# A change to a kernel

A Trainium2 kernel in raw Bass. Each change is traced through the code before it is run; then its result is given, and at the end why.

## The inputs

From the reference program:

~~~python
D_MODEL = 1024
BATCH = 1
SEQ = 512
DEPTH = 1
EPS = 1e-6
CONV_WIDTH = 4
N_BRANCHES = 3
GMLP_WIDTH = D_MODEL
GMLP_GROUPS = 8
GMLP_GROUP_DIM = GMLP_WIDTH // GMLP_GROUPS
GMLP_CHUNK = 128
LRU_WIDTH = D_MODEL
LRU_HEADS = 8
LRU_HEAD_DIM = LRU_WIDTH // LRU_HEADS
LRU_C = 8.0
SSD_WIDTH = D_MODEL
SSD_HEAD_DIM = 64
SSD_HEADS = SSD_WIDTH // SSD_HEAD_DIM
SSD_GROUPS = 4
SSD_HEADS_PER_GROUP = SSD_HEADS // SSD_GROUPS
SSD_STATE = 128
SSD_CHUNK = 128
SSD_CONV_DIM = SSD_WIDTH + 2 * SSD_GROUPS * SSD_STATE
MLP_HIDDEN = 4 * D_MODEL
GMLP_IN = 2 * GMLP_WIDTH
LRU_IN = 2 * LRU_WIDTH
SSD_IN = SSD_WIDTH + SSD_CONV_DIM + SSD_HEADS
GATE_IN = N_BRANCHES * D_MODEL
D_IN = GMLP_IN + LRU_IN + SSD_IN + GATE_IN
SPLIT_POINTS = (GMLP_IN,
                GMLP_IN + LRU_IN,
                GMLP_IN + LRU_IN + SSD_WIDTH,
                GMLP_IN + LRU_IN + SSD_WIDTH + SSD_CONV_DIM,
                GMLP_IN + LRU_IN + SSD_IN)
DEPTH_2 = 2
MEM_LEN = 256
D_FF = 2816
def setup_inputs(seed=0):
    out = dict(first_inputs(seed))
    for name, value in second_inputs(seed + 1).items():
        if name != "x":
            out[name + "_2"] = value
    return out
def setup_inputs(seed=0):
    import zlib
    import numpy as np
    out = dict(_drawn_inputs(seed))
    spreads = {}
    factors = {'lru_b_r': 5.982,
     'lru_b_i': 3.912,
     'ffn1_norm_2': 5.429,
     'mix_norm_2': 3.491,
     'conf_dw_b_2': 6.214,
     'conf_ln_g_2': 36.245,
     'conf_ln_b_2': 36.623,
     'xa_norm_2': 8.0,
     'mem_norm_2': 8.0,
     'ffn2_norm_2': 8.0,
     'final_norm_2': 32.283}
    for name, (base, spread) in spreads.items():
        noise = np.random.default_rng([zlib.crc32(name.encode()), seed]).standard_normal(out[name].shape)
        drawn = base * np.exp(spread * noise) if base else spread * noise
        out[name] = __import__('jax').numpy.asarray(drawn.astype(out[name].dtype))
    for name, factor in factors.items():
        out[name] = (out[name] * factor).astype(out[name].dtype)
    return out
~~~

## The kernel

This version passes the check below. Parts that the changes do not touch are left out, as marked.

~~~python
from contextlib import ExitStack
import numpy as np
import concourse.bass as bass
from concourse import mybir
P = 128
S = 512
D = 1024
KT = D // P
NB = S // P
MEM = 256
EPS = 1e-6
LN_EPS_2 = 1e-5
# ... lines 13 to 56 left out
P0, NPAIR, KTS = {}, {}, {}
_at = 0
for _name, _n, _k in PHASES:
    P0[_name], NPAIR[_name], KTS[_name] = _at, _n, _k
# ... lines 61 to 66 left out
BANK = {}
# ... lines 68 to 109 left out
        self.sem, self.name, self.n = sem, name, 0
# ... lines 111 to 114 left out
    def at(self, *key):
        return Signal.marks.get((self.name, key), 1)
HALF = S // 2
BLOCKED = [f"down{_p}" for _p in range(3)] + [f"{_f}d{_l}{_i}" for _l in range(2) for _f in ("f1", "f2") for _i in range(2)]
BEFORE_BLOCKED = {PHASES[_i][0]: PHASES[_i + 1][0] for _i in range(len(PHASES) - 1) if PHASES[_i + 1][0] in BLOCKED}
A11, S1, S2, A12, S3, S4, A22 = range(7)
FIRST, MIX1, MIX2, SECOND, MIX3, THIRD, MIX4 = range(7)
D12, D12O, D32, D14 = range(4)
# ... lines 123 to 126 left out
def build_program(nc, A, out):
    names = [n for n, _, _ in PHASES]
    last_pair = TOTAL - 1
    with ExitStack() as ctx:
        def sb(name, shape, dt=F32):
            return ctx.enter_context(nc.sbuf_tensor(name, shape, dt))
        def sem(name):
            return ctx.enter_context(nc.semaphore(name))
# ... lines 135 to 156 left out
        mix_shape = [P, KT // 2, 4, HALF]
# ... lines 158 to 161 left out
        def at(off, *shape):
            n = int(np.prod(shape))
            assert off + n <= size, (off, shape, size)
            v = arena[:, off:off + n]
            if len(shape) == 1:
                return v
            dims = "abcd"[:len(shape)]
            return v.rearrange(f"p ({' '.join(dims)}) -> p {' '.join(dims)}", **dict(zip(dims[:-1], shape[:-1])))
# ... lines 170 to 173 left out
        G = [ctx.enter_context(nc.psum_tensor(f"G{i}", [P, S], F32)) for i in range(4)]
        B = [ctx.enter_context(nc.psum_tensor(f"B{i}", [P, S], F32)) for i in range(4)] + G
        s_load = [sem("s_load0"), sem("s_load1")]
        s_whi, s_wlo = sem("s_weights_hi"), sem("s_weights_lo")
        s_mm, s_free = sem("s_panels_multiplied"), sem("s_pairs_evacuated")
# ... lines 179 to 202 left out
        block_p = signal("s_block_product")
        sum_v, op_a, op_v = signal("s_weight_block_sum"), signal("s_weight_block_hi"), signal("s_weight_block_lo")
        seed_a, gone_v = signal("s_bank_seeded"), signal("s_block_evacuated")
# ... lines 206 to 275 left out
        def source(name, i):
            nk = KTS[name]
# ... lines 278 to 375 left out
        def rope_tile(key):
            kind_, t = key
            return {"q": lambda: cut(qkv, t), "k": lambda: cut(qkv, 4 + t), "qi": lambda: cut(qi, t), "ki": lambda: ki}[kind_]()
        cross_steps = [(x, b) for x in range(4) for b in range(NB)]
        def query_bank(l, k):
            return G[2 * (P0[f"xo{l}"] % 2) + k]
        def kv_bank(l, k):
            return G[2 * (P0[f"xk{l}"] % 2) + k]
# ... lines 384 to 396 left out
        block_sums = {S1: (19, 16), S2: (14, 17), S4: (15, 15)}
# ... lines 398 to 405 left out
        def slot(w, j, nk):
            s_ = j % 4
            return w[:, s_ // 2, 4 * (s_ % 2):4 * (s_ % 2) + nk // 2, :]
        def mlp_mix(p):
            v = arena[:, (10 + 2 * (p % 2)) * T:(12 + 2 * (p % 2)) * T]
            return [v[:, x * HALF:(x + 1) * HALF] for x in range(4)]
        def ffn_mix(q):
            return [tmp(b)[:, x:x + HALF] for b in (1 - q, 5 - q) for x in (0, HALF)]
        def last_mix(name):
# ... lines 415 to 422 stand in the diff
            load_x(sp, 0)
            load_x(sp, 1)
            for name in names:
                def load(i, n, q, landed):
                    if not isinstance(n, int) or n >= 2:
                        sp.wait_ge(s_wlo, 2 * n - 2)
                    for (ks, cs), src in source(name, i):
                        sp.dma_start(raw[:, q, ks, cs], src).then_inc(s_load[q], 16)
                    if (name, i) == ("v", 0):
# ... lines 432 to 439 left out
        def ssd_pe(pe, take, turn, panel_of_gb):
            rows_in, rest_in = (0,), (1, 2, 3, 6, 7, 0)
            def row(hh):
                g, r = hh // 4, hh % 4
                bank = take(("row", g, r), (ssd_v, ("seg", g, r)), rows_in)
# ... lines 445 to 447 left out
            for g in range(4):
# ... lines 449 to 454 left out
                bank = take(("cb", g), (ssd_v, ("cb", g)), rest_in)
# ... lines 456 to 462 left out
                for o in range(2):
                    bank = take(("st", g, o), (ssd_v, ("st", g, o)), rest_in)
# ... lines 465 to 468 left out
                for r in range(4):
                    if r % 2 == 0:
                        bank = take(("y", g, r // 2), (ssd_v, ("y", g, r // 2)), rest_in)
# ... lines 472 to 479 left out
                    if r % 2:
                        if r == 1:
                            pe.wait_ge(ssd_v.sem, ssd_v.at("st", g, 1))
                        carried = take(("carried", g, r // 2), (ssd_v, ("carried", g, r // 2)),
# ... lines 484 to 488 left out
        def dsa_pe(pe, l, take, turn, half_kv, rotate, part_of_mixed):
            score_in, turned_in, sums_in, out_in = (2, 3), ((6, 7), (4, 5))[P0[f"xk{l}"] % 2], (0,), ((1,), (0,))
            def scores(s):
# ... lines 492 to 495 left out
                pair_banks = [take(("s", l, s + x), (dsa_v, ("s", l, s + x)), score_in) for x in range(2)]
# ... lines 497 to 501 left out
            def sums(step):
                bank = take(("cln", l, step), (conv_v, ("stat", l, step)), sums_in)
# ... lines 504 to 507 left out
                        pe.wait_ge(conv_p.sem, conv_p.at("add", l, adds["conf", CONV_TAPS - 1, k]))
# ... lines 509 to 514 left out
            for i in range(-3, len(steps)):
# ... lines 516 to 525 left out
                if i >= 0:
# ... lines 527 to 529 left out
                    if hh == 0:
                        obank = take(("o", l, b), (dsa_v, ("o", l, b)), out_in[b % 2])
# ... lines 532 to 548 left out
        def cross_pe(pe, l, take, turn, half_query, part_of_output):
# ... lines 550 to 552 left out
            def scores(s):
# ... lines 554 to 556 left out
                bank = take(("xs", l, s), (xa_a, ("exp", l, s)), score_in)
# ... lines 558 to 562 left out
            for i in range(-3, len(cross_steps)):
# ... lines 564 to 569 left out
                if i >= 0:
# ... lines 571 to 573 left out
                    for d in range(2):
                        if b == 0:
                            out_banks[d] = take(("xo", l, x, d), (xa_v, ("lo", l, 2 * x + d)), out_in)
# ... lines 577 to 590 left out
        def _(pe):
# ... lines 592 to 600 left out
            def take(key, until, among=None):
                if among:
                    b = among[banks.get(among, 0) % len(among)]
                    banks[among] = banks.get(among, 0) + 1
                else:
                    b = banks["next"] % banks["count"]
                    banks["next"] += 1
                if banks["until"][b] is not None:
                    s_, k_ = banks["until"][b]
                    pe.wait_ge(s_.sem, s_.at(*k_))
                banks["until"][b] = until
                BANK[key] = b
                return B[b]
            def turn(key, blocks, until, among=None):
                bank, m = take(key, until, among), None
                for o, src in enumerate(blocks):
                    m = pe.transpose(bank[0:src.shape[1], o * P:o * P + src.shape[0]], src,
                                     ident[0:src.shape[0], 0:src.shape[0]])
                m.then_inc(full.sem, full.mark(*key))
# ... lines 620 to 628 left out
            def tile_order(name, i):
                return tuple(range(KTS[name]))
            def pair(name, i, n, q, first, second, width, ready=None, after=None):
                if not isinstance(n, int) or n >= 2:
                    pe.wait_ge(s_free, n - 1)
                for k, (hi, lo) in enumerate((first, second)):
                    pe.wait_ge(s_wlo, 2 * n + (k + 1))
                    panel(k, G[2 * q + k], hi, lo, tile_order(name, i if isinstance(i, int) else 1), width, ready if isinstance(i, int) and i == 0 else None)\
# ... lines 637 to 645 left out
            def blocks(name):
                nk, (hi, lo) = KTS[name], inner_of(name)
                late = (P0[name] - 1) % 2
                def product(i, m, bank, tiles, start):
                    j, ins = 7 * i + m, None
                    w_h, w_l = slot(w_hi, j, nk), slot(w_lo, j, nk)
                    for p in tiles:
                        if i == 0 and m in (FIRST, SECOND, THIRD):
                            kt = 2 * p + (m != FIRST)
                            pe.wait_ge(s_yl, BASE[name][2] - (nk - 1 - kt))
                        elif i == 0:
                            pe.wait_ge(mix_lo_v.sem, mix_lo_v.at(name, p, {MIX1: D12, MIX2: D12O, MIX3: D32, MIX4: D14}[m]))
                        if m in (FIRST, SECOND, THIRD):
                            x0 = (2 * p + (m != FIRST)) * S + (HALF if m == THIRD else 0)
                            b_h, b_l = hi[:, x0:x0 + HALF], lo[:, x0:x0 + HALF]
                        else:
                            kind_ = {MIX1: D12, MIX2: D12O, MIX3: D32, MIX4: D14}[m]
                            b_h, b_l = m_hi[:, p, kind_, :], m_lo[:, p, kind_, :]
                        for t, (a, b) in enumerate(((w_h, b_h), (w_h, b_l), (w_l, b_h))):
                            ins = pe.matmul(bank[:, 0:HALF], a[:, p, :], b, start=start and p == 0 and t == 0,
                                            stop=p == nk // 2 - 1 and t == 2, skip_group_check=True)
                    if tiles[-1] == nk // 2 - 1 and m < MIX4:
                        ins.then_inc(block_p.sem, block_p.mark(name, i, m))
                    elif tiles[-1] == nk // 2 - 1:
# ... lines 670 to 687 stand in the diff
                    if i:
                        product(i, MIX2, x, every, False)
                        pe.wait_ge(op_v.sem, op_v.at(name, i, A12))
                        product(i, SECOND, y, every, False)
                    else:
                        product(i, MIX2, x, every[:-1], False)
                        pe.wait_ge(op_v.sem, op_v.at(name, i, A12))
                        product(i, SECOND, y, every[:-2], False)
                        product(i, MIX2, x, every[-1:], False)
                        product(i, SECOND, y, every[-2:], False)
                    pe.wait_ge(op_v.sem, op_v.at(name, i, S3))
                    pe.wait_ge(seed_a.sem, seed_a.at(name, i, "z"))
                    product(i, MIX3, z, every, False)
# ... lines 701 to 709 stand in the diff
                pe.matmul(bank[:, 0:n], ones, stat[:, 0:n], start=True, stop=True)\
                  .then_inc(full.sem, full.mark("norm", r))
            def by_tile(sig, key, panel_=0):
                def ready(k, kt):
                    if k == panel_:
                        pe.wait_ge(sig.sem, sig.at(*key, kt))
                return ready
            def sums_after_first(r):
                return lambda i, k: norm_pe(r) if (i, k) == (0, 0) else None
# ... lines 719 to 725 left out
            def turn_params(b):
                n = sum(c for _, c in BATCHES[b])
# ... lines 728 to 735 left out
            for kt in range(KT):
                pe.wait_ge(norm_v.sem, norm_v.at("lo", 0, kt))
                for t, (a, b) in enumerate(((w_hi, n_hi), (w_hi, n_lo), (w_lo, n_hi))):
                    m = pe.matmul(G[0][0:16, :], a[:, 1, kt, 0:16], b[:, kt * S:(kt + 1) * S],
                                  start=(kt == 0 and t == 0), stop=(kt == KT - 1 and t == 2))
            m.then_inc(s_mm, 2)
            def turn_x(i, k):
# ... lines 743 to 748 left out
                if (i, k) == (2, 1):
                    pe.wait_ge(ssd_v.sem, ssd_v.at("ends"))
                    bank = take(("ends",), (ssd_a, ("ends",)))
# ... lines 752 to 768 left out
            def mix(groups):
                pe.wait_ge(gmlp_v.sem, gmlp_v.at("normed", NB - 1))
                for g in groups:
                    bank = take(("mix", g), (gmlp_v, ("mixed", g)))
# ... lines 773 to 777 left out
            def lru_gates(jj):
# ... lines 779 to 781 left out
                for g in range(2):
                    bank = take(("ri", jj, g), (lru_a, ("ri", jj, g)))
# ... lines 784 to 794 left out
            def half_kv(l, x):
                name, i, k, n = kv_panel(l, x // 2)
                if x % 2 == 0:
                    if k == 0 and i + P0[name] > P0[f"xk{l}"]:
                        pe.wait_ge(kv_a.sem, kv_a.at("out", l, x // 2 - 2))
                    elif i + P0[name] > P0[f"xk{l}"]:
# ... lines 801 to 813 left out
            def half_query(l, x):
                i, k, n = x // 4, x % 4 // 2, P0[f"xq{l}"] + x // 4
                if x % 2 == 0:
                    if i == 0:
                        take(("query", l, k), (xa_v, ("q", l, 0)), (2 + k,))
                    elif i == 1:
                        pe.wait_ge(s_free, n - 1)
                    elif k == 0:
# ... lines 822 to 834 left out
            def part_of_mixed(l, k, tiles):
# ... lines 836 to 846 left out
                for kt in tiles:
                    if kt < 2:
                        pe.wait_ge(conv_v.sem, conv_v.at("lo", l, kt))
                    for t, (a, b) in enumerate(((w_hi, hi), (w_hi, lo), (w_lo, hi))):
                        m = pe.matmul(G[2 * (n % 2) + k][:, :], a[:, k, kt, :], b[:, kt * S:(kt + 1) * S],
# ... lines 852 to 870 left out
            def panel_of_gb(p):
# ... lines 872 to 880 left out
                panel(k, G[k], *(branch if k else normed), tile_order("gb", i), S).then_inc(s_mm, 1)
            pe.wait_ge(s_free, P0["gb"] - 1)
            ssd_pe(pe, take, turn, panel_of_gb)
            wide(False)
            def group_sums(g):
                bank = take(("zsum", g), (z_v, ("var", g)))
# ... lines 887 to 894 left out
            for p in range(4):
                gemm(f"up{p}", xn, ready=None if p else by_tile(norm_v, ("lo", 1)), after=None if p else sums_after_first(1))
                if p < 3:
                    blocks(f"down{p}")
                else:
                    gemm(f"down{p}", y, ready=y_ready(BASE[f"down{p}"][2], 8))
            def both_sums(i, k):
                if (i, k) == (0, 0):
                    norm_pe(2)
                    bank = take(("norm", 4), (norm_v, ("var", 4)))
# ... lines 905 to 919 left out
            def rotate(l, key, among=None):
                kind_, t = key
                pe.wait_ge(s_free, P0[{"qi": "qidx", "ki": "kidx"}.get(kind_, kind_) + str(l)] + t // 2 + 1)
                bank = take(("rot", l) + key, (rope_v, ("rot", l) + key), among)
                if kind_ == "ki":
                    twice = take(("twice", l), (rope_v, ("tile", l, "ki", 0)))
# ... lines 926 to 928 left out
                    pe.matmul(twice[:, :], twofold[:, 0, :], kw[0:64, :], start=True, stop=True)\
                      .then_inc(full.sem, full.mark("rot", l, *key))
                    return
                pe.matmul(bank[:, :], rot, rope_tile(key), start=True, stop=True)\
                  .then_inc(full.sem, full.mark("rot", l, *key))
            def values(l):
                hi, lo = normed_for(f"vv{l}")
                for i in range(2):
                    n = P0[f"vv{l}"] + i
                    pe.wait_ge(s_free, n - 1)
                    for k in range(2):
                        pe.wait_ge(s_wlo, 2 * n + k + 1)
                        for b in range(NB):
                            bank = G[2 * (n % 2) + b // 2][:, 256 * (b % 2):256 * (b % 2) + 256]
# ... lines 943 to 951 left out
            def between_panels(l, p):
                if p == 0:
                    norm_pe(5 + 5 * l)
                if p == 3:
                    pe.wait_ge(s_free, P0[f"kidx{l}"] + 1)
                    turn(("w_tok", l), [kw[:, t * P:(t + 1) * P] for t in range(NB)], (rope_v, ("w_tok", l)))
                    bank = take(("rstd_tok", l), (rope_v, ("rstd_tok", l)))
# ... lines 959 to 962 left out
                for key in rotations.get(p, ()):
                    rotate(l, key)
                if p in index_heads:
# ... lines 966 to 968 left out
                    for i in heads:
                        o = 64 * (i % 2)
                        bank = take(("idx", l, b, i), (dsa_a, ("idx", l, b, i)))
                        pe.matmul(bank[:, 0:w], cut(qi, i // 2)[o:o + 64, b * P:(b + 1) * P], ki[o:o + 64, 0:w],
                                  start=True, stop=True).then_inc(full.sem, full.mark("idx", l, b, i))
            for l in range(2):
                def ffn(f, r):
                    for part in range(3):
# ... lines 977 to 980 left out
                        if part < 2:
                            blocks(f"{f}d{l}{part}")
# ... lines 983 to 993 left out
                for kt in range(KT):
                    pe.wait_ge(norm_v.sem, norm_v.at("lo", r + 1, kt))
                    for t, (a, b) in enumerate(((w_hi, hi), (w_hi, lo), (w_lo, hi))):
                        m = pe.matmul(G[2 * (n % 2) + 1][0:INDEX, :], a[:, 1, kt, 0:INDEX], b[:, kt * S:(kt + 1) * S],
# ... lines 998 to 1063 left out
        def tap_product(act, l, kind_, t, k):
# ... lines 1065 to 1072 left out
            elif t == 0:
# ... lines 1074 to 1077 left out
                    act.wait_ge(conv_p.sem, conv_p.at("add", l, a - 4))
                ins = act.activation(tap_buffers[a % 4], src, ACT.Copy, scale=w)
            ins.then_inc(conv_a.sem, conv_a.mark("product", l, kind_, t, k))
# ... lines 1081 to 1083 left out
        def dsa_act(act, l, prep, product):
            mixed_, _ = inner_of(f"mwo{l}")
            def kv_out(p):
                name, i, k, n = kv_panel(l, p)
                if p == 8:
                    act.wait_ge(conv_a.sem, conv_a.at("product", l, *products[-1]))
                dst = cut(xk if name[1] == "k" else xvt, 2 * i + k, MEM)
                ins = act.activation(dst, kv_bank(l, k)[:, 0:MEM], ACT.Copy)
# ... lines 1092 to 1099 left out
            for i in range(-2, len(steps)):
# ... lines 1101 to 1112 left out
                if p is not None and i < 30:
                    name, _, k, n = kv_panel(l, p)
# ... lines 1115 to 1123 left out
                if p is not None:
                    if i == 30:
                        name, _, k, n = kv_panel(l, p)
# ... lines 1127 to 1187 left out
        def _(act):
# ... lines 1189 to 1193 left out
            def prep(n, q, landed, k):
# ... lines 1195 to 1202 left out
                elif isinstance(n, int):
# ... lines 1204 to 1206 left out
            def product(n, k):
                act.wait_ge(s_mm, 2 * n + (k + 1))
            def evacuate(name, store, unroll=False):
                def body(i, n, q, landed):
                    for k in range(2):
                        prep(n, q, landed, k)
                        if k == 0 and (not isinstance(n, int) or n >= 1):
                            act.wait_ge(s_free, n)
                        product(n, k)
                        ins = store(i, k, G[2 * q + k])
                        if k == 1:
                            ins.then_inc(s_free, 1)
                loop_pairs(act, name, body, unroll=unroll)
            def squared_relu(name, r=None):
                def body(i, n, q, landed):
# ... lines 1222 to 1230 left out
                    if last:
# ... lines 1232 to 1235 left out
                        operand_hi(down, 0, S2)
                        operand_hi(down, 0, A12)
                        seed(down, 0, "y")
# ... lines 1239 to 1250 left out
                    if down:
                        for kind_ in (D12, D12O, D32, D14):
                            mix_hi(down, i, kind_, mlp_mix(i))
                loop_pairs(act, name, body, peel=0 if r is None else 2, unroll=name in BEFORE_BLOCKED)
            def swiglu(name, r=None, more=None):
                def body(i, n, q, landed):
                    down = BEFORE_BLOCKED.get(name)
                    last = down and i == NPAIR[name] - 1
                    if last:
# ... lines 1260 to 1264 left out
                        operand_hi(down, 0, S2)
                        operand_hi(down, 0, A12)
                        seed(down, 0, "y")
# ... lines 1268 to 1277 left out
                    elif r is not None and isinstance(i, int) and i == 0:
# ... lines 1279 to 1284 left out
                    if down and i % 2:
                        for kind_ in (D12, D12O, D32, D14):
# ... lines 1287 to 1290 left out
            def operand_hi(name, i, m):
                n, nk, j = P0[name] + i, KTS[name], 7 * i + m
                if m == A11:
                    act.wait_ge(s_load[n % 2], LANDED[n])
                elif m in (S1, S2, S3, S4):
                    act.wait_ge(sum_v.sem, sum_v.at(name, i, m))
                if i == 0 and m < A12:
                    act.wait_ge(s_mm, 2 * n - (m != S2))
                elif m == A12:
                    act.wait_ge(s_mm, 2 * n)
                else:
                    act.wait_ge(block_p.sem, block_p.at(name, *((i, m - 4) if m > A12 else (i - 1, m + 3))))
# ... lines 1303 to 1307 left out
            def next_half_hi(name, x):
# ... lines 1309 to 1311 left out
                if x < 3:
                    act.wait_ge(block_p.sem, block_p.at(name, 3, SECOND + x))
                else:
                    act.wait_ge(s_mm, 2 * n)
                ins = act.activation(w_hi[:, k, half, :], raw[:, n % 2, half, k * P:(k + 1) * P], ACT.Copy)
                if x % 2:
                    ins.then_inc(s_whi, 1)
                else:
                    ins.then_inc(op_a.sem, op_a.mark(name, "next", k))
            def mix_hi(name, p, kind_, values):
# ... lines 1322 to 1334 stand in the diff
                    if i:
                        operand_hi(name, i, A12)
                        seed(name, i, "y")
                    operand_hi(name, i, S3)
                    if i:
                        operand_hi(name, i, S4)
                    seed(name, i, "z")
                    if i == 0:
                        operand_hi(name, i, S4)
# ... lines 1344 to 1349 stand in the diff
                            next_half_hi(name, x)
                next_half_hi(name, 3)
            def only_prep(name, more=None):
                def body(i, n, q, landed):
                    for k in range(2):
                        prep(n, q, landed, k)
                        if more:
                            more(i, k, n)
                loop_pairs(act, name, body, unroll=bool(more))
# ... lines 1359 to 1423 left out
            for i in range(4):
                n = P0["v"] + i
                for k in range(2):
# ... lines 1427 to 1430 left out
                    ins = act.activation(cut(vt, 2 * i + k), G[2 * (n % 2) + k][:, :], ACT.Gelu_apprx_tanh)
# ... lines 1432 to 1449 left out
            for i in range(4):
                n = P0["u"] + i
                for k in range(2):
# ... lines 1453 to 1456 left out
                    ins = act.activation(cut(u, 2 * i + k), G[2 * (n % 2) + k][:, :], ACT.Gelu_apprx_tanh)
# ... lines 1458 to 1473 left out
            def lru_inputs(j):
# ... lines 1475 to 1480 left out
                act.activation(xpad[j % 2][:, 3:3 + S], G[2 * q][:, :], ACT.Copy).then_inc(lru_a.sem, lru_a.mark("x", j))
# ... lines 1482 to 1487 left out
                act.activation(lt[2 + j % 2], G[2 * q + 1][:, :], ACT.Gelu_apprx_tanh).then_inc(s_free, 1)
# ... lines 1489 to 1503 left out
            def gate_a(i):
# ... lines 1505 to 1509 left out
                act.activation(tmp(i % 2), G[2 * q][:, :], ACT.Sigmoid, bias=col("b_gate", i)).then_inc(s_ao, 1)
# ... lines 1511 to 1529 left out
            for i in range(NPAIR["xbc"]):
                n = P0["xbc"] + i
                q = n % 2
                for k in range(2):
# ... lines 1534 to 1539 left out
                    ins = act.activation(cpad[j % 4][:, 3:3 + S], G[2 * q + k][:, :], ACT.Copy)
# ... lines 1541 to 1549 left out
            def after_panel_of_gb(p):
# ... lines 1551 to 1553 left out
                if k == 0:
# ... lines 1555 to 1557 left out
                    act.activation(tmp(5), G[0][:, :], ACT.Tanh, bias=half_bias[:, i:i + 1], scale=0.5).then_inc(s_ao, 1)
# ... lines 1559 to 1573 left out
            for i in range(NPAIR["z"]):
                n = P0["z"] + i
                q = n % 2
                for k in range(2):
# ... lines 1578 to 1583 left out
                    elif k == 0:
                        act.wait_ge(ssd_v.sem, ssd_v.at("out", 3, 1))
                    ins = act.activation(tmp(2 + k), G[2 * q + k][:, :], ACT.Silu)
# ... lines 1587 to 1595 left out
            for i in range(NPAIR["cgate"]):
                n = P0["cgate"] + i
                q = n % 2
                for k in range(2):
# ... lines 1600 to 1603 left out
                    ins = act.activation(cut(c_gate, 2 * i + k), G[2 * q + k][:, :], ACT.Sigmoid,
# ... lines 1605 to 1622 left out
            for p in range(4):
                squared_relu(f"up{p}", None if p else 1)
                if p < 3:
                    blocks(f"down{p}")
# ... lines 1627 to 1638 left out
            for l in range(2):
# ... lines 1640 to 1653 left out
                for p, (name, i, k) in enumerate(mix):
# ... lines 1655 to 1666 left out
                    if name in ("qidx", "q", "k"):
# ... lines 1668 to 1670 left out
                        dst = cut(qi if name == "qidx" else qkv, 2 * i + k + (4 if name == "k" else 0))
# ... lines 1672 to 1792 left out
        def rope(dve, link, l, key, part):
            x = rope_tile(key)
            dve.wait_ge(full.sem, full.at("rot", l, *key))
            dve.tensor_tensor(part, B[BANK.get(("rot", l) + key, 0)][:, :], sincos_r[:, 1, :], ALU.mult)\
               .then_inc(rope_v.sem, rope_v.mark("rot", l, *key))
            plain = B[BANK.get(("twice", l), 0)][:, :] if key[0] == "ki" else x
            link(dve.tensor_tensor(x, plain, sincos_r[:, 0, :], ALU.mult))
            dve.tensor_tensor(x, x, part, ALU.add).then_inc(rope_v.sem, rope_v.mark("tile", l, *key))
            dve.wait_ge(rope_v.sem, rope_v.at("tile", l, *key))
# ... lines 1802 to 1829 left out
        def dsa_dve(dve, link, l, lo_of, prep_lo):
# ... lines 1831 to 1869 left out
            for i in range(-3, len(steps)):
# ... lines 1871 to 1881 left out
                if p is not None:
                    name, _, k, n = kv_panel(l, p)
# ... lines 1884 to 1930 left out
        def _(dve):
# ... lines 1932 to 1936 left out
            def chained(name, body, per_pair, unroll, peel=0, extra=0):
                base = count["n"]
                def wrapped(i, n, q, landed):
                    first = isinstance(i, int) and i == 0
                    count["n"] = 0
                    count["more"] = i * per_pair + (base if first else base + extra)
                    body(i, n, q, landed)
                    assert count["n"] == per_pair + (extra if first else 0)
                loop_pairs(dve, name, wrapped, unroll=unroll, peel=peel)
                count["n"], count["more"] = base + per_pair * NPAIR[name] + extra, 0
            def prep_lo(n, q, k):
# ... lines 1948 to 1955 left out
                elif isinstance(n, int):
# ... lines 1957 to 1961 left out
            def only_prep(name, extra=None):
                def body(i, n, q, landed):
                    for k in range(2):
                        prep_lo(n, q, k)
                        if extra:
                            extra(2 * i + k)
                loop_pairs(dve, name, body, unroll=bool(extra) or P0[name] < 2)
            def product(n, k):
                dve.wait_ge(s_mm, 2 * n + (k + 1))
            def lo_of(dst, value, hi):
                return dve.tensor_tensor(dst, value, hi.bitcast(F32), ALU.subtract)
            def operand_sum(name, i, m):
                n, nk = P0[name] + i, KTS[name]
                a, b = {S1: (quarter(n, 0, 1, nk), quarter(n, 1, 1, nk)), S3: (quarter(n, 0, 1, nk), quarter(n, 0, 0, nk)),
                        S2: (quarter(n, 0, 0, nk), operand(n, S1, nk)), S4: (quarter(n, 1, 0, nk), operand(n, S2, nk))}[m]
                if m == S1:
                    dve.wait_ge(s_load[n % 2], LANDED[n])
                elif m == S2:
                    dve.wait_ge(sum_v.sem, sum_v.at(name, i, S1))
                elif m == S4:
                    dve.wait_ge(sum_v.sem, sum_v.at(name, i, S2))
                dve.tensor_tensor(operand(n, m, nk), a, b, ALU.add).then_inc(sum_v.sem, sum_v.mark(name, i, m))
            def operand_lo(name, i, m):
                n, nk, j = P0[name] + i, KTS[name], 7 * i + m
# ... lines 1986 to 2004 left out
            def mix_value(name, p, kind_, values, even, odd):
                e1, e2, o1, o2 = even[:, 0:HALF], even[:, HALF:S], odd[:, 0:HALF], odd[:, HALF:S]
                if kind_ == D12:
                    ins = dve.tensor_tensor(values[kind_], e1, e2, ALU.subtract)
                elif kind_ == D32:
# ... lines 2010 to 2015 left out
            def mix_lo(name, p, kind_, values):
                dve.wait_ge(mix_a.sem, mix_a.at(name, p, kind_))
                lo_of(m_lo[:, p, kind_, :], values[kind_], m_hi[:, p, kind_, :]).then_inc(mix_lo_v.sem, mix_lo_v.mark(name, p, kind_))
            def blocks(name, scale):
                def evacuate(i, bank, panel_, tokens, sign, after):
                    dst = cut(h, 2 * i + panel_)[:, tokens * HALF:(tokens + 1) * HALF]
                    if after:
                        dve.wait_ge(gone_v.sem, gone_v.at(name, i, after))
                    return dve.scalar_tensor_tensor(dst, bank[:, 0:HALF], sign * scale, dst, ALU.mult, ALU.add)
                def next_sum(name, i, m):
                    if i < 3:
                        operand_sum(name, i + 1, m)
                def next_lo(name, i, x):
                    if i < 3:
                        operand_lo(name, i + 1, (A11, S1, S2)[x])
                    else:
                        next_half_lo(name, x)
                def evacuate_y(i, y):
                    dve.wait_ge(block_p.sem, block_p.at(name, i, SECOND))
# ... lines 2035 to 2043 stand in the diff
                        operand_sum(name, i, S4)
                    operand_lo(name, i, S3)
                    dve.wait_ge(block_p.sem, block_p.at(name, i, MIX1))
                    evacuate(i, extra, 0, 1, 1.0, None).then_inc(gone_v.sem, gone_v.mark(name, i, "q12"))
                    if i == 0:
                        mix_value(name, KTS[name] // 2 - 1, D14, last_mix(name), *last_tiles(name))
                    operand_lo(name, i, S4)
                    if i:
                        next_sum(name, i, S1)
                    evacuate(i, extra, 1, 1, -1.0, None).then_inc(gone_v.sem, gone_v.mark(name, i, "q22"))
# ... lines 2054 to 2068 stand in the diff
                    next_lo(name, i, 2)
                last_of(3)
                next_half_lo(name, 3)
            def first_operands(name, at_):
                if at_ == -1:
                    for m in (S1, S3, S2, S4):
                        operand_sum(name, 0, m)
                if at_ == 0:
                    operand_lo(name, 0, A11)
# ... lines 2078 to 2081 left out
                if at_ == 2:
                    operand_lo(name, 0, S2)
# ... lines 2084 to 2088 left out
            def residual(name, scale=1.0, more=None):
                def body(i, n, q, landed):
                    for k in range(2):
# ... lines 2092 to 2094 left out
                        ins = dve.scalar_tensor_tensor(cut(h, 2 * i + k), G[2 * q + k][:, :], scale, cut(h, 2 * i + k),
# ... lines 2096 to 2102 left out
            def follow(name, scale, r, gain=None, g0=0, more_of=None):
                def body(i, n, q, landed):
                    for k in range(2):
# ... lines 2106 to 2109 left out
                        ins = dve.scalar_tensor_tensor(cut(h, j), G[2 * q + k][:, :], scale, cut(h, j), ALU.mult, ALU.add)
# ... lines 2111 to 2137 left out
            def norm_rstd(r, n=S, dst=rstd):
                dve.wait_ge(norm_a.sem, norm_a.at("std", r))
                link(dve.reciprocal(dst[:, 0:n], stat[:, 0:n]))
            def squared_relu(name, r=None):
                def body(i, n, q, landed):
# ... lines 2143 to 2160 left out
                    for k in range(2):
                        product(n, k)
                        dve.scalar_tensor_tensor(tmp(2 * q + k), G[2 * q + k][:, :], 0.0, rstd[:, :], ALU.max, ALU.mult)\
# ... lines 2164 to 2169 left out
                        if last and k == 0:
# ... lines 2171 to 2174 left out
                            mix_lo(down, i, D12, mlp_mix(i))
                            first_operands(down, 1)
                        elif last:
                            first_operands(down, 2)
                    squares(ins)
                    if last:
# ... lines 2181 to 2183 left out
                        mix_lo(down, i, D12O, mlp_mix(i))
                        low(1)
                        mix_lo(down, i, D32, mlp_mix(i))
# ... lines 2187 to 2191 left out
                    if down:
                        for kind_ in (D12, D12O, D32, D14):
                            mix_value(down, i, kind_, mlp_mix(i), tmp(4), tmp(5))
                        for kind_ in (D12, D12O, D32, D14):
                            mix_lo(down, i, kind_, mlp_mix(i))
# ... lines 2197 to 2200 left out
                chained(name, body, 1, name in BEFORE_BLOCKED, peel=0 if r is None else 2, extra=0 if r is None else 1)
            def swiglu(name, r=None, more=None):
                def body(i, n, q, landed):
# ... lines 2204 to 2210 left out
                    if last:
# ... lines 2212 to 2214 left out
                        mix_lo(down, i // 2, D12, values)
                        dve.wait_ge(s_free, n)
                        product(n, 0)
                        dve.tensor_tensor(tmp(q), G[2 * q][:, :], rstd[:, :], ALU.mult).then_inc(s_ao, 1)
                        first_operands(down, 1)
                        product(n, 1)
                        dve.tensor_tensor(tmp(4 + q), G[2 * q + 1][:, :], rstd[:, :], ALU.mult).then_inc(s_free, 1)
# ... lines 2222 to 2229 left out
                        mix_lo(down, i // 2, D12O, values)
                        dve.wait_ge(s_yh, 2 * i + (BASE[name][1] + 2))
                        lo_of(cut(inner_of(name)[1], i), odd, cut(inner_of(name)[0], i)).then_inc(s_yl, 1)
                        mix_lo(down, i // 2, D32, values)
# ... lines 2234 to 2239 left out
                    elif first:
# ... lines 2241 to 2244 left out
                    dve.tensor_tensor(tmp(q), G[2 * q][:, :], rstd[:, :], ALU.mult).then_inc(s_ao, 1)
# ... lines 2246 to 2248 left out
                    dve.tensor_tensor(tmp(4 + q), G[2 * q + 1][:, :], rstd[:, :], ALU.mult).then_inc(s_free, 1)
# ... lines 2250 to 2257 left out
                    if down and i % 2:
                        for kind_ in (D12, D12O, D32, D14):
                            mix_value(down, i // 2, kind_, ffn_mix(q), tmp(3 - q), tmp(2 + q))
                        for kind_ in (D12, D12O, D32, D14):
                            mix_lo(down, i // 2, kind_, ffn_mix(q))
# ... lines 2263 to 2297 left out
            def log1p_square(dst, e, a, b):
                link(dve.tensor_tensor(a, e, b, ALU.mult))
                link(dve.tensor_tensor(b, a, a, ALU.mult))
                link(dve.tensor_scalar(dst, b, 1.0 / 17, None, ALU.mult))
            def log1p_terms(dst, b, first, last):
                for d in range(first, last - 1, -2):
                    link(dve.scalar_tensor_tensor(dst, dst, 1.0 / d, b, ALU.add, ALU.mult))
            def log1p(dst, e, a, b):
                log1p_ratio(e, a, b)
                log1p_square(dst, e, a, b)
                log1p_terms(dst, b, 15, 3)
                link(dve.scalar_tensor_tensor(dst, dst, 1.0, a, ALU.add, ALU.mult))
# ... lines 2310 to 2320 left out
            def params_out(b):
                n = sum(c for _, c in BATCHES[b])
# ... lines 2323 to 2350 left out
            dve.tensor_scalar(z, G[0][0:16, :], small[0:16, 176:177], None, ALU.add).then_inc(s_free, 1)
# ... lines 2352 to 2490 left out
            for name, i in SLOTS:
# ... lines 2492 to 2508 left out
                else:
# ... lines 2510 to 2512 left out
                    dve.tensor_tensor(cut(merged, i), G[2 * q + 1][:, :], tmp(i % 2), ALU.mult).then_inc(s_free, 1)
# ... lines 2514 to 2651 left out
            for l in range(2):
# ... lines 2653 to 2672 left out
                for p, (name, i, k) in enumerate(mix):
# ... lines 2674 to 2689 left out
                    if name == "conv":
# ... lines 2691 to 2693 left out
                        dst = (av[k][:, 30:30 + S], tmp(4 + k), bg[k], hc[k][:, 2:2 + S], tmp(2 + k))[i]
# ... lines 2695 to 2771 left out
        def _(pool):
# ... lines 2773 to 2776 left out
            for dst, src in ((g_bc, A["gmlp_ln_g"]), (b_bc, A["gmlp_ln_b"]),
                             (bs_bc, A["gmlp_b_s"].rearrange("o g t -> o (g t)"))):
                pool.dma_start(dst, src.to_broadcast([P, D])).then_inc(s_gb, 16)
# ... lines 2780 to 2798 left out
                    pool.wait_ge(conv_a.sem, conv_a.at("product", l, kind_, t, k))
                    if t > 1:
                        pool.wait_ge(conv_p.sem, conv_p.at("add", l, adds[kind_, t - 1, k]))
# ... lines 2802 to 2804 left out
                    ins.then_inc(conv_p.sem, conv_p.mark("add", l, a))
                    if (kind_, t, k) == ("short", 2, 1):
                        for x in range(2):
                            pool.wait_ge(conv_p.sem, conv_p.at("add", l, adds["short", 2, x]))
# ... lines 2809 to 2847 left out
~~~

## The check

Each version is built for the chip and then run in the instruction-level simulator with its race detector on. The run must end, and the outputs must be finite and agree with the reference within bounds. A version can fail by a data race, a semaphore race, a deadlock, NaN or inf, wrong values, a read of memory that it has not written, or a refusal by the build. The simulator fills memory that was never written with NaN and refuses most reads of bytes that still belong to an earlier tile. The race detector takes semaphore waits and drains, with what follows from them, as order. Queue order serves between TensorE's matmuls and transposes, except in the row-tile case below; on another engine it does not order a compute instruction's write after an earlier compute instruction's read, whatever the distance. It also counts as data races, when nothing orders them, two engines on one PSUM bank and 32-partition quadrant, reads included; two matmuls from different row tiles of one tiling mode into one bank and quadrant; and two Pool instructions in which different Q7 cores both read or both write the same 16 partitions, the cores being counted from each operand's start partition. A wait on an engine's compute instruction covers its earlier compute instructions. Most reads of SBUF or PSUM bytes last written under another tensor's name are refused, padding included.

## Change 1, to the kernel above

~~~diff
--- before.py
+++ after.py
@@ -415,8 +415,8 @@
             return mlp_mix(3) if name[0] == "d" else ffn_mix((P0[name] - 1) % 2)
         def accumulators(name, i):
             late = (P0[name] - 1) % 2
-            x = G[2 * (1 - late) + 1] if i % 2 == 0 else B[BANK.get(("blocks", name, i), 0)]
-            return x, G[2 * late], G[2 * late + 1], G[2 * (1 - late)]
+            x, extra = (B[BANK.get((key, name, i), 0)] for key in ("blocks", "extra"))
+            return x, G[2 * (1 - late)], G[2 * late], G[2 * late + 1], extra
         block = ctx.enter_context(nc.Block())
         @block.sync
         def _(sp):
@@ -670,18 +670,12 @@
                         ins.then_inc(s_mm, 2)
                 for i in range(4):
                     n, every = P0[name] + i, range(nk // 2)
-                    if i == 0:
-                        pe.wait_ge(s_free, n - 1)
-                    if i % 2:
-                        take(("blocks", name, i), (gone_v, (name, i, "x")))
-                    elif i:
-                        pe.wait_ge(gone_v.sem, gone_v.at(name, i - 2, "x"))
-                    x, y, z, extra = accumulators(name, i)
+                    take(("blocks", name, i), (gone_v, (name, i, "x")))
+                    take(("extra", name, i), (gone_v, (name, i, "q22")))
+                    x, y, z, w, extra = accumulators(name, i)
                     pe.wait_ge(op_v.sem, op_v.at(name, i, A11))
                     product(i, FIRST, x, every, True)
                     pe.wait_ge(op_v.sem, op_v.at(name, i, S1))
-                    if i:
-                        pe.wait_ge(gone_v.sem, gone_v.at(name, i - 1, "q22"))
                     product(i, MIX1, extra, every, True)
                     pe.wait_ge(op_v.sem, op_v.at(name, i, S2))
                     pe.wait_ge(seed_a.sem, seed_a.at(name, i, "y"))
@@ -701,9 +695,9 @@
                     pe.wait_ge(op_v.sem, op_v.at(name, i, S4))
                     product(i, THIRD, x, every, False)
                     pe.wait_ge(s_wlo, 2 * n + 2)
-                    pe.wait_ge(gone_v.sem, gone_v.at(name, i, "z"))
-                    product(i, MIX4, z, every, False)
-                pe.wait_ge(gone_v.sem, gone_v.at(name, 3, "q22"))
+                    pe.wait_ge(seed_a.sem, seed_a.at(name, i, "w"))
+                    product(i, MIX4, w, every, False)
+                pe.wait_ge(gone_v.sem, gone_v.at(name, 3, "y"))
             def norm_pe(r, n=S, among=None):
                 bank = take(("norm", r), (norm_v, ("var", r)), among)
                 pe.wait_ge(norm_v.sem, norm_v.at("summed", r, KT - 1))
@@ -1322,13 +1316,14 @@
                 act.wait_ge(mix_v.sem, mix_v.at(name, p, kind_))
                 act.activation(m_hi[:, p, kind_, :], values[kind_], ACT.Copy).then_inc(mix_a.sem, mix_a.mark(name, p, kind_))
             def seed(name, i, which):
-                x, y, z, _ = accumulators(name, i)
-                act.wait_ge(block_p.sem, block_p.at(name, i, FIRST if which == "y" else MIX2))
-                if which == "y" and i:
-                    act.wait_ge(gone_v.sem, gone_v.at(name, i - 1, "y"))
+                x, y, z, w, _ = accumulators(name, i)
+                act.wait_ge(block_p.sem, block_p.at(name, i, {"y": FIRST, "z": MIX2, "w": MIX3}[which]))
+                if which == "w" or i == 0:
+                    act.wait_ge(s_free, P0[name] + i - (which == "y"))
                 else:
-                    act.wait_ge(s_free, P0[name] + i)
-                act.activation((y if which == "y" else z)[:, 0:HALF], x[:, 0:HALF], ACT.Copy)\
+                    act.wait_ge(gone_v.sem, gone_v.at(name, i - 1, which))
+                dst, value = {"y": (y, x), "z": (z, x), "w": (w, z)}[which]
+                act.activation(dst[:, 0:HALF], value[:, 0:HALF], ACT.Copy)\
                    .then_inc(seed_a.sem, seed_a.mark(name, i, which))
             def blocks(name):
                 for i in range(4):
@@ -1344,6 +1339,8 @@
                         mix_hi(name, KTS[name] // 2 - 1, D14, last_mix(name))
                     operand_hi(name, i, A22)
                     for x in range(3):
+                        if x == 1:
+                            seed(name, i, "w")
                         if i < 3:
                             operand_hi(name, i + 1, (A11, S1, S2)[x])
                         else:
@@ -2035,9 +2032,9 @@
                     evacuate(i, y, 0, 0, 1.0, None).then_inc(gone_v.sem, gone_v.mark(name, i, "y"))
                 def last_of(i):
                     dve.wait_ge(s_mm, 2 * (P0[name] + i) + 2)
-                    evacuate(i, accumulators(name, i)[2], 1, 0, -1.0, None).then_inc(s_free, 1)
+                    evacuate(i, accumulators(name, i)[3], 1, 0, -1.0, None).then_inc(s_free, 1)
                 for i in range(4):
-                    x, y, z, extra = accumulators(name, i)
+                    x, y, z, _, extra = accumulators(name, i)
                     if i:
                         last_of(i - 1)
                         operand_lo(name, i, A12)
@@ -2054,15 +2051,13 @@
                     operand_lo(name, i, A22)
                     if i:
                         next_sum(name, i, S3)
-                        evacuate_y(i, y)
-                        next_lo(name, i, 0)
+                    else:
+                        mix_lo(name, KTS[name] // 2 - 1, D14, last_mix(name))
+                    evacuate_y(i, y)
+                    next_lo(name, i, 0)
+                    next_sum(name, i, S2)
                     dve.wait_ge(block_p.sem, block_p.at(name, i, MIX3))
                     evacuate(i, z, 1, 1, -1.0, "q22").then_inc(gone_v.sem, gone_v.mark(name, i, "z"))
-                    if i == 0:
-                        mix_lo(name, KTS[name] // 2 - 1, D14, last_mix(name))
-                        next_lo(name, i, 0)
-                        evacuate_y(i, y)
-                    next_sum(name, i, S2)
                     next_lo(name, i, 1)
                     dve.wait_ge(block_p.sem, block_p.at(name, i, THIRD))
                     evacuate(i, x, 0, 1, 1.0, "q12").then_inc(gone_v.sem, gone_v.mark(name, i, "x"))
~~~

### Trace

1. The diff, hunk by hunk.
   - `accumulators`: x and extra become two taken banks per i. y = `G[2*(1-late)]`, z = `G[2*late]`, and a new w = `G[2*late+1]`.
   - PE `blocks`, first hunk: the s_free wait at i == 0, the gone_v wait on x of i-2 and the wait on "q22" of i-1 are replaced by two `take` calls.
   - PE `blocks`, second hunk: MIX4 goes to w after `seed_a` "w" instead of to z after `gone_v` "z". The closing wait becomes `gone_v` (3, "y").
   - ACT `seed`: new choice of waits, and a third seed that copies z into w.
   - ACT `blocks`: `seed(name, i, "w")` is issued at x == 1.
   - DVE `last_of`: reads w (index 3).
   - DVE `blocks`: `mix_lo` D14, `evacuate_y`, `next_lo(.., 0)` and `next_sum` S2 move before the MIX3 wait and the z evacuation.

2. Taken banks. Two takes per i give eight takes over the phase. If the left-out `wide(False)` sets the count to 4, starting at bank b:
   - i=0 has x=b, extra=b+1; i=1 has b+2, b+3; i=2 returns to b, b+1.
   - `if banks["until"][b] is not None` then waits for (0,"x") on b and (0,"q22") on b+1.
   - DVE marks "x" after its THIRD evacuation and "q22" after the second extra evacuation, so each reuse follows the last DVE read of that bank.
   - ACT's reads of x (seeds y and z) precede MIX2 and MIX3 by the seed_a waits, and THIRD comes after both on PE.
   
   The removed waits are covered for x and extra.

3. G banks on entry. Let n = P0[name]. The pair n-1 used parity late; the pair n-2 used 1-late.
   - Seed y at i=0 waits `s_free >= n-1`, so pairs up to n-2 are evacuated and `G[2*(1-late)]` is free.
   - Seed z at i=0 waits `s_free >= n`, which frees `G[2*late]`.
   - Seed w at i=0 also waits n; its bank is `G[2*late+1]`.
   - PE reaches y, z and w only after the seed_a waits, and so inherits these.
   
   The entry is ordered.

4. G banks across trips. For i=1 and i=3:
   - seed y waits (i-1,"y") and seed z waits (i-1,"z"), each the DVE read of the bank that the seed overwrites.
   - seed w waits `s_free >= n+i`, which `last_of(i-1)` supplies after reading w.
   
   Writes after reads are closed here.

5. Accumulation over seeds. Products into y, z and w use start False. The PSUM page of the Trainium skill says that ACT writes do not alter the has_written bits, and that a matmul adds where a bit is set. Full-panel products such as those in `up` write `G[2*q+k]` over all columns and set them. No start=True reaches these banks within the phase, so seeds are added onto. w starts from z after MIX3, which is the former content of z when MIX4 began. The arithmetic is preserved.

6. Does the new seed make a cycle? PE before MIX4 waits for seed w.
   - ACT reaches it after `operand_hi(i, A22)` (index 6, waiting for block_p index 2, MIX2) and `operand_hi(i+1, A11)` (waiting for index 3, SECOND of i). At i=3 the substitute `next_half_hi(.., 0)` waits for SECOND too.
   - Seed w itself waits for MIX3, which PE issues before MIX4 and which needs S3 and seed z, both earlier on ACT.
   - DVE's `next_lo(.., 0)` depends on ACT's A11, ahead of seed w.
   - At i=0 `mix_lo` D14 needs ACT's `mix_hi`, printed before A22.
   
   No cycle appears in the printed lines.

7. Exit. The next pair, n+4, has parity 1-late and lands on y and the unused `G[2*(1-late)+1]`. Its s_free wait of n+3 does not cover y of i=3, but `gone_v.at(name, 3, "y")` does. Pair n+5 waits `s_free >= n+4`, supplied by `last_of(3)`, which is after the z evacuation on DVE. Closed for DVE. ACT's seed w of i=3 precedes MIX4 and hence the s_mm that `last_of` awaits, so that closes too.

8. `next_sum` S2 moved ahead of MIX3: it writes `operand(n+1, S2)`. `block_sums` lists S2 as (14, 17), two positions, apparently by parity; the body of `operand` is left out. Nothing printed shows a conflict.

9. Who else touches z between MIX3 and its reuse? The DVE lines are `dve.wait_ge(block_p.sem, block_p.at(name, i, MIX3))` and `evacuate(i, z, 1, 1, -1.0, "q22")`, a read of z columns 0 to 255 on 128 partitions. The new ACT line reads `value[:, 0:HALF]` with value = z, after block_p MIX3 and `s_free >= P0+i`. Both start from the same MIX3 increment. Is there an order between them?
   - ACT before DVE would need a DVE wait on `seed_a` "w", or on something ACT signals later. The evacuation's waits are MIX3 and `gone_v` "q22", DVE's own. Its last printed dependence on ACT is `next_lo(.., 0)`, which concerns A11 of i+1 (or the half 0 of the last trip), issued on ACT before seed w.
   - DVE before ACT would need ACT to wait for `gone_v` "z" of this i. For "w" the branch taken is `if which == "w" or i == 0`, s_free only; that value was posted by `last_of(i-1)`, before this evacuation. PE's MIX3 carries no knowledge of it either.
   - The old code had PE wait for "z" before MIX4 and no ACT read of z, so the pair of reads is new.
   
   At i=0, i=1 and i=3 the situation is the same.

10. Does a read against a read count? The PSUM page states that any two engines on one bank and 32-partition quadrant collide, ScalarE-read with VectorE-read included. The check says the same. Both operands cover all four quadrants of bank `G[2*late]`.

11. Similar pairs: seeds y and z read x while DVE evacuates extra, w or y, which are different banks; x is evacuated only after THIRD, which follows seed z. Only z is exposed.

12. Forecast: the waits for reuse, the seeds and the exit hold. The unordered ACT and DVE reads of z's bank arise in the first block of the first blocked phase, on every trip and whatever the timing, ahead of any output comparison. A PSUM bank race is the expected first failure.

Verdict before the run: it fails with a data race (chance of passing: 5 in 100).

### Result

The version failed with a data race.

~~~text
PsumBankConflict: PSUM bank conflict (core 0): DVE READ(G0) and the earlier Activation READ(G0) both use PSUM bank 0, partitions 0-31, and nothing orders them: the earlier instruction is Activation instruction #416 and engine DVE is only synchronized with Activation instructions through #415.
Prior Instruction I-20411 : ACT Activation wait:S[s_pairs_evacuated]>=61 out=[dt.float32@G1_set:[[512, 128], [1, 256]]] in=[dt.float32@G0_set:[[512, 128], [1, 256]], 0, 1, 0] func=ActivationFunctionType.Copy  update:S[s_bank_seeded]++1
Current Instruction I-26708 : DVE TensorScalarPtr wait:S[s_block_evacuated]>=2 out=[dt.float32@h_set+768:[[4096, 128], [1, 256]]] in=[dt.float32@G0_set:[[512, 128], [1, 256]], -1, dt.float32@h_set+768:[[4096, 128], [1, 256]]] op0=AluOpType.mult reverse0=False op1=AluOpType.add reverse1=False apply_transpose=False is_tensor_scalar_addr=False is_scalar_tensor_tensor=True is_tensor_tensor_scan=False negate_second_output=False  update:S[s_block_evacuated]++1
~~~

## Trying a fix

Step 9 found this. Activation #416, `seed(0, "w")` from G0 to G1, stands one past #415, all that DVE knows of when it evacuates z from G0. DVE must wait for `seed_a` "w"; an ACT wait for `gone_v` "z" would make MIX4 await that evacuation again.

~~~diff
--- before.py
+++ after.py
@@ -2058,4 +2058,5 @@
                     next_sum(name, i, S2)
                     dve.wait_ge(block_p.sem, block_p.at(name, i, MIX3))
+                    dve.wait_ge(seed_a.sem, seed_a.at(name, i, "w"))
                     evacuate(i, z, 1, 1, -1.0, "q22").then_inc(gone_v.sem, gone_v.mark(name, i, "z"))
                     next_lo(name, i, 1)
~~~

The wait puts ACT's read of z before DVE's on every trip. Seed w needs only MIX3, an `s_free` value that `last_of(i - 1)` posted earlier, and ACT work ahead of it that rests on earlier DVE lines, so no cycle appears. The remaining risk is a fault hidden so far, likely in the left-out `operand` or `wide`, from the moved `next_sum` or the taken banks. Chance of passing: 85 in 100.

The patched version passed the check.

The run confirms that one wait closes the race in the simulator; the patched version was not run on a chip. The wait cures the fault by ordering DVE's z evacuation, and with it the DVE lines after it, behind seed w. The MIX3 wait kept beside it is redundant, since the seed waits for MIX3. The forecast's "that `last_of(i - 1)` posted earlier" fails at i=0: the pair before the phase posted that value. Its doubt about `operand` and `wide` guessed at left-out lines.

## Why change 1 failed

The check's rule decides the case, and the Trainium skill's PSUM page gives the same one: two engines on one bank and quadrant conflict, reads included. A shared wait on MIX3 orders neither reader against the other. Before change 1 no seed read z. A chip can be harmed: that page reports PSUM_COLLISION and wrong data for overlapping ScalarE and VectorE reads. No chip run is shown.

The trace in hindsight. The forecast was right, by the reported cause. Steps 9 and 10 decided it, and both hold in what they decide: the missing order, and the rule for a read against a read.

One detail of step 9 is false at i=0, the trip in the message: `last_of(i-1)` runs only under `if i:`, so the s_free value there was posted by the evacuation of the pair before the phase. The missing order is the same. Step 1 says without limit that `evacuate_y` and `next_lo(.., 0)` move before the MIX3 wait; that is so only at i=0, since under `if i:` both already stood before it.

Step 2 rested on the left-out `wide(False)` for its count of 4, step 5 on earlier writes having set the bits, and step 8 on the left-out body of `operand`. The patched version passes with those parts of the change as they were, so the doubts about bank reuse, deadlock, exit and the earlier `next_sum` are settled for the simulator.

To carry over. When a change makes a second engine read a PSUM bank that another engine evacuates, check that the two reads are ordered, directly or through another engine's waits, or that they touch different quadrants; a shared wait on the producing matmul does not order them.
